# A change to a kernel

A Trainium2 kernel in raw Bass. Each change is traced through the code before it is run; then its result is given, and at the end why.

## The inputs

From the reference program:

~~~python
D_MODEL = 1024
BATCH = 1
SEQ = 256
DEPTH = 1
DEC_BATCH = 8
DEC_SEQ = 1
PAST_LEN = 2048
PAGE_SIZE = 128
C_CONF = D_MODEL
CONF_GROUPS = 16
K_CONF = 31
D_INNER = D_MODEL
SSM_HEAD_DIM = 64
N_SSM_HEADS = D_INNER // SSM_HEAD_DIM
N_SSM_GROUPS = 4
D_STATE = 128
K_SSM = 4
CHUNK = 128
CONV_DIM = D_INNER + 2 * N_SSM_GROUPS * D_STATE
D_MIX = C_CONF + D_INNER
IN_COLS = 2 * C_CONF + D_INNER + CONV_DIM + N_SSM_HEADS
N_EXPERT_GROUPS = 4
EXPERTS_PER_GROUP = 4
N_EXPERTS = N_EXPERT_GROUPS * EXPERTS_PER_GROUP
TOP_K = 2
D_FF_EXPERT = D_MODEL // 2
PLE_DIM = 256
EPS = 1e-6
kernel_name = 'hybrid_conv_ssd_hmoe_step'
~~~

The reference program's inputs, by name, type and shape:

~~~text
x_prompt: float32 [1, 256, 1024]
x_sample: float32 [8, 1, 1024]
p_prompt: float32 [1, 1, 256, 256]
p_sample: float32 [1, 8, 1, 256]
state_conf_conv: float32 [1, 8, 30, 1024]
state_ssm_conv: float32 [1, 8, 3, 2048]
state_ssm: float32 [1, 8, 16, 64, 128]
g_mix: float32 [1, 1024]
w_in: float32 [1, 1024, 5136]
conf_dw_w: float32 [1, 31, 1024]
conf_dw_b: float32 [1, 1024]
conf_ln_g: float32 [1, 1024]
conf_ln_b: float32 [1, 1024]
ssm_conv_w: float32 [1, 4, 2048]
ssm_conv_b: float32 [1, 2048]
dt_bias: float32 [1, 16]
a_log: float32 [1, 16]
d_skip: float32 [1, 16]
ssm_norm_g: float32 [1, 1024]
w_out: float32 [1, 2048, 1024]
g_ffn: float32 [1, 1024]
w_rg: float32 [1, 1024, 4]
b_rg: float32 [1, 4]
w_re: float32 [1, 1024, 16]
b_re: float32 [1, 16]
w_gate_e: float32 [1, 16, 1024, 512]
w_up_e: float32 [1, 16, 1024, 512]
w_down_e: float32 [1, 16, 512, 1024]
g_ple: float32 [1, 1024]
w_ple_gate: float32 [1, 1024, 1024]
w_ple: float32 [1, 256, 1024]
g_final: float32 [1024]
~~~

## The kernel

This version passes the check below. Parts that the changes do not touch are left out, as marked.

~~~python
from contextlib import ExitStack
import numpy as np
import concourse.bass as bass
from concourse import mybir
ALU = mybir.AluOpType
ACT = mybir.ActivationFunctionType
AX = mybir.AxisListType
F32 = mybir.dt.float32
I32 = mybir.dt.int32
P = 128
D = 1024
KD = D // P
NPR = 256
NSM = 8
T = NPR + NSM
KC = 31
KS = 4
NH = 16
HD = 64
NG = 4
NX = 16
Q = 128
NE = 16
CAP = 64
MAXQ = -(-T // CAP)
PAIRS = NE // 2
FF = 512
EPS = 1e-6
SLOT = 2048
MIXR = 4
MOER = 12
# ... lines 32 to 41 stand in the diff
_at = 0
for _n, _w in (("g_mix", 8), ("conv_b", 8), ("ln_g", 8), ("ln_b", 8), ("ssm_g", 8), ("g_ffn", 8), ("g_ple", 8),
# ... lines 44 to 46 left out
NPRM = _at
def build(nc, xT, pT, w_in, w_dt, w_out, w_moe, w_router, b_router, w_pleg, w_ple, params, hparams,
          conf_s, ssm_s, state_s, yT, conf_p_out, ssm_p_out, h_p_out, conf_s_out, ssm_s_out, h_s_out):
    with ExitStack() as ctx:
        def sb(name, shape, dt=F32):
            return ctx.enter_context(nc.sbuf_tensor(name, shape, dt))
        def sem(name):
            return ctx.enter_context(nc.semaphore(name))
        ring = sb("ring", [P, MOER, SLOT])
        h = sb("h", [P, KD, T])
        u = sb("u", [P, KD, T])
        prm = sb("prm", [P, NPRM])
        ident = sb("ident", [P, P])
        mean_k = sb("mean_k", [P, P])
# ... lines 61 to 66 stand in the diff
        xraw_s = sb("xraw_s", [P, NX, KS, NSM])
        xbc = sb("xbc", [P, NX, T])
        btok = sb("btok", [P, 2, NG, P])
        hst = sb("hst", [P, D])
        cbm = sb("cbm", [P, 2, NG, P])
        mexp = sb("mexp", [P, 2, 4, P])
# ... lines 73 to 79 stand in the diff
        htok = sb("htok", [P, 6, NH])
        chd = sb("chd", [P, KD, 16])
        dtx = sb("dtx", [P, KD, NSM])
        wdt = sb("wdt", [P, KD, NH])
        scratch = ring[:, MIXR:MOER, :].rearrange("p a b -> p (a b)")
# ... lines 85 to 90 stand in the diff
        xdt = x0[:, 0:2 * D].rearrange("p (c n) -> p c n", c=2)
        xdec = x0[:, 2 * D:4 * D].rearrange("p (c n) -> p c n", c=2)
        a0 = xbc[:, :, :].rearrange("p a b -> p (a b)")
# ... lines 94 to 105 left out
        before = c0[:, 896:1024]
# ... lines 107 to 117 left out
        tot = r0[:, 510:526]
# ... lines 119 to 128 stand in the diff
        SC = [7, 2]
# ... lines 130 to 137 stand in the diff
        stat_ready = sem("stat_ready")
        rs_ready = sem("rs_ready")
        u_ready = sem("u_ready")
        proj_ready = sem("proj_ready")
        proj_evac = sem("proj_evac")
        glu_ready = sem("glu_ready")
# ... lines 144 to 147 left out
        conv_done = sem("conv_done")
        conv_s_done = sem("conv_s_done")
        xconv_done = sem("xconv_done")
        xbc_ready = sem("xbc_ready")
        ln_mean = sem("ln_mean")
        ln_xc = sem("ln_xc")
        ln_sq = sem("ln_sq")
        ln_var = sem("ln_var")
        ln_rs = sem("ln_rs")
        ln_n = sem("ln_n")
        a_out_ready = sem("a_out_ready")
# ... lines 159 to 170 left out
        dif_ready = sem("dif_ready")
        exp_ready = sem("exp_ready")
        ea_ready = sem("ea_ready")
# ... lines 174 to 177 left out
        y_ready = sem("y_ready")
        hp_done = sem("hp_done")
# ... lines 180 to 186 left out
        y_s_ready = sem("y_s_ready")
        ycat_ready = sem("ycat_ready")
        gsq_ready = sem("gsq_ready")
# ... lines 190 to 195 stand in the diff
            ("conf_p", "ssm_p", "h_p", "conf_s", "ssm_s", "h_s", "y")]
# ... lines 197 to 202 stand in the diff
        pos_psum = sem("pos_psum")
# ... lines 204 to 217 left out
        ytok_ready = sem("ytok_ready")
# ... lines 219 to 227 stand in the diff
        h_ple = sem("h_ple")
        yo_ready = sem("yo_ready")
        block = ctx.enter_context(nc.Block())
        @block.sync
        def _(sp):
# ... lines 233 to 240 stand in the diff
                src = w_in[n] if n < NWIN else w_out[n - NWIN]
                sp.dma_start(ring[:, n % MIXR, :], src).then_inc(mix_loaded[n % MIXR], 16)
            last_user = {n % MIXR: n for n in range(NWIN + NWOUT)}
            for j in range(MOER):
                s = MOE_SLOT[j]
# ... lines 246 to 252 stand in the diff
                    sp.wait_ge(snew_ready, KD)
                else:
                    sp.wait_ge(out_h_s, 16 * KD)
                    sp.wait_ge(y_s_ready, KD)
                sp.dma_start(ring[:, s, :], w_moe[0, j]).then_inc(moe_loaded[j], 16)
# ... lines 258 to 261 left out
            sp.wait_ge(routes, 1)
            end = sp.value_load(nsteps[0:1, 0:1], min_val=PAIRS, max_val=PAIRS * MAXQ)
            with sp.If(end > PAIRS):
                with sp.Fori(PAIRS, end, PAIRS) as first:
                    with sp.Fori(0, PAIRS) as pair:
# ... lines 267 to 276 stand in the diff
        def _(pool):
# ... lines 278 to 290 left out
            pool.dma_start(glu_s[:, :, 0:KC - 1, :], conf_s).then_inc(in_cs, 16)
            pool.dma_start(xraw_s[:, :, 0:KS - 1, :], ssm_s).then_inc(in_ss, 16)
            pool.dma_start(state, state_s).then_inc(in_st, 16)
            def new_states(i):
                pool.wait_ge(outer_ready, i + 1)
# ... lines 296 to 308 stand in the diff
                    pool.dma_start(ssm_s_out, xraw_s[:, :, 1:, :]).then_inc(out_ssm_s, 16)
# ... lines 310 to 312 left out
            pool.wait_ge(glu_ready, KD)
            pool.dma_start(conf_p_out, glu[:, :, NPR:]).then_inc(out_conf_p, 16)
            pool.dma_start(conf_s_out, glu_s[:, :, 1:, :]).then_inc(out_conf_s, 16)
            for i in range(2, KD):
# ... lines 317 to 326 stand in the diff
            g.iota(iota_s, [[1, P]], base=0, channel_multiplier=0, allow_small_or_imprecise_dtypes=True)
            g.iota(iota4, [[1, 4]], base=0, channel_multiplier=0, allow_small_or_imprecise_dtypes=True)\
                .then_inc(pool_self, 1)
# ... lines 330 to 338 stand in the diff
            n_self = [0]
            def link(ins):
# ... lines 341 to 359 stand in the diff
            act.wait_ge(dt_act, 1)
            a.activation(hs[:, 1, :], hs[:, 0, :], ACT.Abs).then_inc(dt_act, 1)
            act.wait_ge(dt_act, 2)
            a.activation(hs[:, 1, :], hs[:, 1, :], ACT.Exp, scale=-1.0).then_inc(dt_act, 1)
            a.activation(hp[:, 1:2], hp[:, 1:2], ACT.Exp).then_inc(dt_act, 1)
            def evacuate(s):
                kind, i = W_IN_ORDER[s]
                if kind == "g" and i >= 2:
                    act.wait_ge(glu_ready, i - 1)
                for q in range(2):
                    n = 2 * s + q
                    bank = n % 4 if s < NEARLY else n % 2
                    act.wait_ge(proj_ready, n + 1)
                    if kind == "g":
                        ins = a.activation(asg[:, q, i % 2, :], ps[:, bank, 0:T], ACT.Sigmoid if q else ACT.Copy)
                    elif kind == "x":
                        a.activation(xraw[:, 2 * i + q, KS - 1:], ps[:, bank, 0:NPR], ACT.Copy)
                        ins = a.activation(xraw_s[:, 2 * i + q, KS - 1, :], ps[:, bank, NPR:T], ACT.Copy)
# ... lines 378 to 386 stand in the diff
                        a.activation(hs[:, 4, c * Q:(c + 1) * Q], hs[:, 3, c * Q:(c + 1) * Q], ACT.Exp, scale=-1.0,
                                     bias=hs[:, 3, (c + 1) * Q - 1:(c + 1) * Q])
                    a.activation(hs[:, 4, NPR:T], hs[:, 5, NPR:T], ACT.Exp).then_inc(dt_act, 1)
            def exp_of(i):
                act.wait_ge(dif_ready, i + 1)
# ... lines 392 to 397 left out
            def decode(i):
# ... lines 399 to 406 left out
                for b in range(NSM):
                    ins = a.activation(outer[:, i % 2, b, :], ps[:, 2 + b // 4, (b % 4) * P:(b % 4 + 1) * P], ACT.Copy,
                                       scale=dtx[:, i, b:b + 1])
                ins.then_inc(outer_ready, 1)
            def keep_c(gr):
                act.wait_ge(cbc_psum, gr + 1)
                if gr >= 2:
                    act.wait_ge(y_s_ready, 2 * gr - 2)
# ... lines 415 to 421 stand in the diff
            act.wait_ge(xconv_done, NX // 2 + 1)
            a.activation(xbc[:, :, NPR:T], xbc[:, :, NPR:T], ACT.Silu).then_inc(xbc_ready, 1)
# ... lines 424 to 428 left out
            for i in range(2 * NG):
# ... lines 430 to 436 left out
                else:
# ... lines 438 to 458 stand in the diff
            a.activation(e2, t1, ACT.Exp).then_inc(r_act, 1)
            for t in range(2):
# ... lines 461 to 471 stand in the diff
                act.wait_ge(xg_psum, step + 1)
                a.activation(xg.rearrange("p (b c) n -> p b (c n)", b=2), ps[:, 5:7, :], ACT.Copy).then_inc(xg_ready, 1)
                act.wait_ge(hidt_psum, step)
                a.activation(hidt, ps[:, 2, :].rearrange("p (k n) -> p k n", k=4), ACT.Copy).then_inc(hidt_ready, 1)
# ... lines 476 to 493 stand in the diff
            tr = nc.tensor.transpose
            def mean_of(x, bank, w, n0=0, n=KD):
# ... lines 496 to 504 stand in the diff
                ins = mm(ps[0:NH, 7, 0:T], wdt[:, k, :], u[:, k, :], start=(k == 0), stop=(k == KD - 1))
            ins.then_inc(dt_ready, 1)
            def project(s):
                pe.wait_ge(mix_loaded[s % MIXR], 16 * (s // MIXR + 1))
                wv = ring[:, s % MIXR, :].rearrange("p (k n) -> p k n", k=KD)
# ... lines 510 to 516 stand in the diff
                    ins.then_inc(proj_ready, 1)
            def spread(i):
                c, gr = divmod(i, NG)
# ... lines 520 to 549 left out
            def spread_rows(m, gr, out_sem):
                if m == 12:
                    pe.wait_ge(outer_ready, 2 * gr + 2)
                elif gr:
                    pe.wait_ge(cbc_ready, gr)
# ... lines 555 to 557 left out
                for b in range(NSM):
# ... lines 559 to 565 stand in the diff
                for c in range(2):
# ... lines 567 to 597 left out
            for i in range(2 * NG):
# ... lines 599 to 603 left out
                else:
# ... lines 605 to 636 stand in the diff
                for k in range(KD):
                    ins = mm(ps[0:tn, 7, 20 * t:20 * t + 20], u[:, k, t0:t0 + tn], wr[:, k, :],
# ... lines 639 to 656 left out
            def gather():
                for c in range(KD):
                    for t, (_, tn) in enumerate(TOK):
# ... lines 660 to 666 stand in the diff
            end = pe.value_load(nsteps[0:1, 1:2], min_val=PAIRS + 1, max_val=PAIRS * MAXQ + 1)
# ... lines 668 to 673 stand in the diff
                        for k in range(4):
                            for e in range(2):
# ... lines 676 to 678 left out
                                wv = ring[:, MOE_SLOT[j], :].rearrange("p (k n) -> p k n", k=4)
# ... lines 680 to 711 left out
# ... lines 712 to 738 stand in the diff
            n_self = [0]
            def link(ins):
                n_self[0] += 1
                ins.then_inc(dve_self, 1)
                dve.wait_ge(dve_self, n_self[0])
            def mark(ins):
# ... lines 745 to 757 stand in the diff
# ... lines 758 to 791 left out
            def decode_conv(j):
                dve.wait_ge(glu_ready, j + 1)
                pr = prod[:, 0:KC * NSM].rearrange("p (k b) -> p k b", k=KC)
                link(v.tensor_tensor(pr, glu_s[:, j], cw[:, j * KC:(j + 1) * KC].unsqueeze(2).to_broadcast([P, KC, NSM]),
                                     ALU.mult))
                link(v.tensor_reduce(cat[:, j, NPR:T], pr.rearrange("p k b -> p b k"), AX.X, ALU.add))
                v.tensor_scalar(cat[:, j, NPR:T], cat[:, j, NPR:T], par("conv_b", j), None, ALU.add)\
                    .then_inc(conv_s_done, 1)
# ... lines 800 to 818 left out
            def conv(j, k0, k1):
# ... lines 820 to 830 stand in the diff
                    if k < 2:
                        ins = v.tensor_scalar(acc, src, w, None if q else par("conv_b", j), ALU.mult,
                                              *(() if q else (ALU.add,)))
                    else:
                        dve.wait_ge(dve_self, at_tap[q])
                        ins = v.scalar_tensor_tensor(out=acc, in0=src, scalar=w, in1=acc, op0=ALU.mult, op1=ALU.add)
                    at_tap[q] = mark(ins)
# ... lines 838 to 851 stand in the diff
            v.tensor_tensor(hs[:, E, 0:NPR], hs[:, DT, 0:NPR], hs[:, DEC, 0:NPR], ALU.mult).then_inc(hrow_ready, 1)
# ... lines 853 to 908 left out
            def decode(i):
# ... lines 910 to 919 left out
                v.scalar_tensor_tensor(out=cat[:, 8 + i, NPR:T], in0=xbc[:, i, NPR:T], scalar=par("d_skip", i),
                                       in1=cat[:, 8 + i, NPR:T], op0=ALU.mult, op1=ALU.add).then_inc(y_s_ready, 1)
            dve.wait_ge(xbc_ready, NX // 2 + 1)
# ... lines 923 to 964 stand in the diff
# ... lines 965 to 1021 left out
            link(v.tensor_scalar(nr, mc, float(CAP), None, ALU.is_gt))
# ... lines 1023 to 1028 stand in the diff
                    ins = v.tensor_scalar(sel[:, t, :], iota_s, gs1[:, t, :], None, ALU.is_equal)
# ... lines 1030 to 1035 left out
            dve.wait_ge(m_out_ready, KD)
            link(make_sel())
# ... lines 1038 to 1044 stand in the diff
            dve.wait_ge(routes, 1)
            end = dve.value_load(nsteps[0:1, 1:2], min_val=PAIRS + 1, max_val=PAIRS * MAXQ + 1)
            steps = dve.value_load(nsteps[0:1, 0:1], min_val=PAIRS, max_val=PAIRS * MAXQ)
            with dve.Fori(1, end) as step:
# ... lines 1049 to 1066 left out
                for c in range(KD):
                    dve.wait_ge(sc_psum[c % 2], 4 * step - 3 + c // 2)
                    v.tensor_tensor(h[:, c, :], h[:, c, :], ps[:, SC[c % 2], 0:T], ALU.add).then_inc(sc_added[c % 2], 1)
            dve.wait_ge(sc_added[0], 4 * steps + 1)
            dve.wait_ge(sc_added[1], 4 * steps + 1)
# ... lines 1072 to 1080 stand in the diff
    f = lambda a: np.asarray(a)
# ... lines 1082 to 1084 left out
    def slots(w, k, n):
        w = f(w)
        return w.reshape(k, P, w.shape[1] // n, n).transpose(2, 1, 0, 3).reshape(-1, P, k * n)
# ... lines 1088 to 1095 left out
    prm = [col(x["g_mix"], 8), col(x["conf_dw_b"], 8), col(x["conf_ln_g"], 8), col(x["conf_ln_b"], 8),
           col(x["ssm_norm_g"], 8), col(x["g_ffn"], 8), col(x["g_ple"], 8), col(x["g_final"], 8),
           col(np.repeat(f(x["d_skip"])[0], HD), 8), col(x["ssm_conv_b"], 16),
           feat(f(x["conf_dw_w"])[0], 8).reshape(P, -1), feat(f(x["ssm_conv_w"])[0], 16).reshape(P, -1)]
    rows = lambda a, b: np.concatenate([f(a).reshape(NPR, -1), f(b).reshape(NSM, -1)], axis=0)
    ar = {
        "xT": feat(rows(x["x_prompt"], x["x_sample"]), KD),
# ... lines 1103 to 1114 stand in the diff
        "ssm_s": feat(f(x["state_ssm_conv"])[0].transpose(1, 0, 2), NX),
# ... lines 1116 to 1144 left out
~~~

## The check

Each version is built for the chip and then run in the instruction-level simulator with its race detector on. The run must end, and the outputs must be finite and agree with the reference within bounds. A version can fail by a data race, a semaphore race, a deadlock, NaN or inf, wrong values, a read of memory that it has not written, or a refusal by the build. The simulator fills memory that was never written with NaN and refuses most reads of bytes that still belong to an earlier tile. The race detector takes semaphore waits and drains, with what follows from them, as order. Queue order serves between TensorE's matmuls and transposes, except in the row-tile case below; on another engine it does not order a compute instruction's write after an earlier compute instruction's read, whatever the distance. It also counts as data races, when nothing orders them, two engines on one PSUM bank and 32-partition quadrant, reads included; two matmuls from different row tiles of one tiling mode into one bank and quadrant; and two Pool instructions in which different Q7 cores both read or both write the same 16 partitions, the cores being counted from each operand's start partition. A wait on an engine's compute instruction covers its earlier compute instructions. Most reads of SBUF or PSUM bytes last written under another tensor's name are refused, padding included.

## Change 1, to the kernel above

~~~diff
--- before.py
+++ after.py
@@ -32,10 +32,11 @@
 NWIN = 20
 NWOUT = 8
 MOE_SLOT = [8, 4, 5, 6, 7, 9, 10, 11, 0, 1, 2, 3]
-W_IN_ORDER = [(kind, i) for g in range(4) for kind, i in (("g", g), ("x", 2 * g), ("x", 2 * g + 1))] + \
-             [("g", g) for g in range(4, 8)] + [("z", i) for i in range(4)]
-NEARLY = 12
+W_IN_ORDER = [(c[0], int(c[1])) for c in "g0 x0 x1 g1 x2 x3 g2 g3 x4 x5 g4 x6 x7 g5 g6 g7 z0 z1 z2 z3".split()]
+NEARLY = 13
 SLOT_AFTER = {0: 14, 2: 15, 4: 16, 5: 17, 6: 18, 7: 19}
+POOL_CONV = 2
+NORM_BANK = [None, 4, 0, 4, 4]
 AT = {ki: n for n, ki in enumerate(W_IN_ORDER)}
 TOK = [(0, 128), (128, 128), (256, 8)]
 PRM = {}
@@ -61,6 +62,7 @@
         mean_g = sb("mean_g", [P, P])
         causal = sb("causal", [P, P])[:, :]
         eps = sb("eps", [P, 1])
+        warm = sb("warm", [P, 12])
         glu = sb("glu", [P, KD, KC - 1 + NPR])
         cat = sb("cat", [P, 2 * KD, T])
         xraw = sb("xraw", [P, NX, KS - 1 + NPR])
@@ -73,7 +75,6 @@
         ea = sb("ea", [P, 4, P])
         prod = sb("prod", [P, 256])
         asg = sb("asg", [P, 2, 2, T])
-        lnv = asg[:, :, :, :].rearrange("p a b n -> p (a b) n")
         cdec = sb("cdec", [P, 4])
         hp = sb("hp", [NH, 2])
         hs = sb("hs", [NH, 6, T])
@@ -85,6 +86,8 @@
         state = scratch[:, 0:8192].rearrange("p (j b n) -> p j b n", j=KD, b=NSM)
         outer = scratch[:, 8192:10240].rearrange("p (q b n) -> p q b n", q=2, b=NSM)
         glu_s = scratch[:, 10240:12224].rearrange("p (j k b) -> p j k b", j=KD, k=KC)
+        part = outer[:, :, :, :].rearrange("p q b n -> p q (b n)")
+        part_sum = scratch[:, 14336:14336 + 4 * NPR]
         zs = scratch[:, 12224:12224 + KD * T].rearrange("p (j n) -> p j n", j=KD)
         cbc = scratch[:, 14336:16384].rearrange("p (q b n) -> p q b n", q=2, b=NSM)
         x0 = xraw[:, :, :].rearrange("p a b -> p (a b)")
@@ -119,10 +122,13 @@
         mc = r0[:, 526:527]
         nr = r0[:, 527:528]
         iota4 = r0[:, 528:532]
-        nsteps = sb("nsteps", [P, 2], I32)
-        pt = cat[:, 8:10, :]
-        sg = cat[:, 10:12, :]
+        nsteps = sb("nsteps", [P, 3], I32)
+        pt = btok[:, :, :, :].rearrange("p c g n -> p (c g n)")[:, 0:2 * T].rearrange("p (k n) -> p k n", k=2)
+        w_ple_k = [hst[:, :], cbm[:, :, :, :].rearrange("p c g n -> p (c g n)")]
+        pw = cat[:, 8:16, :]
+        sg = a0[:, 0:4 * T].rearrange("p (q n) -> p q n", q=4)
         yo = cat[:, 0:8, :]
+        sq2 = x0[:, 0:KD * T].rearrange("p (j n) -> p j n", j=KD)
         ps = ctx.enter_context(nc.psum_tensor("ps", [P, 8, 512], F32))
         XT = [2, 3, 5, 6]
         BC = [4, 7]
@@ -130,8 +136,9 @@
         def par(name, i=0, n=None):
             a, w = PRM[name]
             return prm[:, a + i:a + i + (1 if n is None else n)]
-        in_x, in_prm, in_h, in_dt, in_cs, in_ss, in_st, in_wr, in_p = [sem("in_" + n) for n in
-            ("x", "prm", "hparams", "wdt", "conf_s", "ssm_s", "state", "router", "ple")]
+        in_x = [sem(f"in_x{i}") for i in range(2)]
+        in_prm, in_h, in_dt, in_cs, in_ss, in_st, in_wr, in_p = [sem("in_" + n) for n in
+            ("prm", "hparams", "wdt", "conf_s", "ssm_s", "state", "router", "ple")]
         consts = sem("consts")
         mix_loaded = [sem(f"mix_loaded{i}") for i in range(MIXR)]
         sq_ready = sem("sq_ready")
@@ -190,6 +197,7 @@
         gstat = sem("gstat")
         grs = sem("grs")
         m_out_ready = sem("m_out_ready")
+        out_used = sem("out_used")
         o_psum = sem("o_psum")
         o_added = sem("o_added")
         out_conf_p, out_ssm_p, out_h_p, out_conf_s, out_ssm_s, out_h_s, out_y = [sem("out_" + n) for n in
@@ -197,6 +205,7 @@
         log_psum = sem("log_psum")
         utok_psum = sem("utok_psum")
         utok_ready = sem("utok_ready")
+        utok_last = sem("utok_last")
         r_dve = sem("r_dve")
         r_act = sem("r_act")
         assigned = sem("assigned")
@@ -219,9 +228,16 @@
         sc_psum = [sem(f"sc_psum{q}") for q in range(2)]
         sc_added = [sem(f"sc_added{q}") for q in range(2)]
         selw_parts = sem("selw_parts")
+        part_ready = sem("part_ready")
+        part_used = sem("part_used")
+        pconv_done = sem("pconv_done")
+        g_root = sem("g_root")
+        ln_root = sem("ln_root")
+        pw_psum = sem("pw_psum")
+        pw_ready = sem("pw_ready")
         gs_moved = sem("gs_moved")
         sel_half = sem("sel_half")
-        ple_loaded = sem("ple_loaded")
+        ple_loaded = [sem(f"ple_loaded{i}") for i in range(4)]
         gate_psum = sem("gate_psum")
         gate_sig = sem("gate_sig")
         gate_mul = sem("gate_mul")
@@ -233,8 +249,12 @@
             def read(n):
                 if n < NWIN:
                     sp.wait_ge(proj_ready, 2 * n + 2)
+                elif n < NWIN + NWOUT // 2:
+                    sp.wait_ge(out_used, n - NWIN + 1)
                 else:
-                    sp.wait_ge(o_psum, n - NWIN + 1)
+                    sp.wait_ge(o_psum, 2 * (n - NWIN - NWOUT // 2) + 2)
+            for i in range(2):
+                sp.dma_start(h[:, 4 * i:4 * i + 4, :], xT[:, 4 * i:4 * i + 4, :]).then_inc(in_x[i], 16)
             for n in range(NWIN + NWOUT):
                 if n >= MIXR:
                     read(n - MIXR)
@@ -246,7 +266,7 @@
                 if s < MIXR:
                     read(last_user[s])
                 elif s >= 9:
-                    sp.wait_ge(ycat_ready, 1)
+                    sp.wait_ge(ycat_ready, NG)
                     sp.wait_ge(out_conf_s, 16)
                     sp.wait_ge(y_s_ready, KD)
                 elif s == 8:
@@ -267,10 +287,13 @@
                         for j in range(MOER):
                             sp.wait_ge(moe_used[j], first + pair)
                             sp.dma_start(ring[:, MOE_SLOT[j], :], w_moe[pair, j]).then_inc(moe_loaded[j], 16)
-            for i in range(5):
+            for i in range(4):
                 sp.wait_ge(moe_used[i], end)
-                sp.dma_start(ring[:, MOE_SLOT[i], :], w_pleg[i] if i < 4 else w_ple).then_inc(ple_loaded, 16)
-            sp.wait_ge(out_y, 16 * KD)
+                sp.dma_start(ring[:, MOE_SLOT[i], :], w_pleg[i]).then_inc(ple_loaded[i], 16)
+            for j in range(0, KD, 2):
+                sp.wait_ge(yo_ready, j + 2)
+                sp.dma_start(yT[:, j:j + 2], yo[:, j:j + 2]).then_inc(out_y, 16)
+            sp.wait_ge(out_y, 16 * KD // 2)
             for s, n in ((out_conf_p, 1), (out_ssm_p, 1), (out_h_p, 1), (out_conf_s, 1), (out_ssm_s, 1), (out_h_s, KD)):
                 sp.wait_ge(s, 16 * n)
         @block.gpsimd
@@ -296,13 +319,30 @@
                 g.tensor_tensor(state[:, i], state[:, i], outer[:, i % 2], ALU.add).then_inc(snew_ready, 1)
                 pool.wait_ge(snew_ready, i + 1)
                 pool.dma_start(h_s_out[:, i], state[:, i]).then_inc(out_h_s, 16)
+            def add_part(q):
+                n = min(4, KC - 4 * q) * NPR
+                pool.wait_ge(part_ready, q + 1)
+                if q > 1:
+                    pool.wait_ge(part_used, q - 1)
+                g.tensor_tensor(part_sum[:, 0:n], part_sum[:, 0:n], part[:, q % 2, 0:n], ALU.add).then_inc(part_used, 1)
             pool.wait_ge(in_cs, 16)
             for j in range(KD):
                 pool.wait_ge(proj_evac, 2 * AT["g", j] + 2)
                 g.tensor_tensor(glu[:, j, KC - 1:], asg[:, 0, j % 2, 0:NPR], asg[:, 1, j % 2, 0:NPR], ALU.mult)
                 g.tensor_tensor(glu_s[:, j, KC - 1, :], asg[:, 0, j % 2, NPR:T], asg[:, 1, j % 2, NPR:T],
                                 ALU.mult).then_inc(glu_ready, 1)
-                if j == 3:
+                if j == POOL_CONV:
+                    for q in range(1, 4):
+                        add_part(q)
+                if j == POOL_CONV + 1:
+                    for q in range(4, 8):
+                        add_part(q)
+                    for n in (2 * NPR, NPR):
+                        pool.wait_ge(part_used, 7 + (n == NPR))
+                        out = part_sum[:, 0:n] if n > NPR else cat[:, POOL_CONV, 0:NPR]
+                        g.tensor_tensor(out, part_sum[:, 0:n], part_sum[:, n:2 * n], ALU.add)\
+                            .then_inc(part_used if n > NPR else pconv_done, 1)
+                if j == 4:
                     pool.wait_ge(proj_evac, 2 * NEARLY)
                     pool.dma_start(ssm_p_out, xraw[:, :, NPR:]).then_inc(out_ssm_p, 16)
                     pool.wait_ge(in_ss, 16)
@@ -317,10 +357,14 @@
                 new_states(i)
             pool.wait_ge(hp_done, NG)
             pool.dma_start(h_p_out, hst[:, :]).then_inc(out_h_p, 16)
-            pool.wait_ge(m_out_ready, KD)
+            pool.wait_ge(ln_n, 4)
             pool.wait_ge(out_conf_p, 16)
             pool.dma_start(wr, w_router).then_inc(in_wr, 16)
             pool.dma_start(br, b_router).then_inc(in_wr, 16)
+            pool.wait_ge(out_h_p, 16)
+            pool.dma_start(pt, pT).then_inc(in_p, 16)
+            for k in range(2):
+                pool.dma_start(w_ple_k[k], w_ple[k]).then_inc(in_p, 16)
             g.memset(ones, 1.0)
             g.memset(before, 1.0)
             g.memset(r0[:, 0:528], 0.0)
@@ -330,9 +374,6 @@
             pool.wait_ge(pool_self, 2)
             g.affine_select(out=before, in_=before, compare_op=ALU.is_gt, fill=0.0, base=0,
                             pattern=[[1, P]], channel_multiplier=-1).then_inc(consts, 1)
-            for j in range(KD):
-                pool.wait_ge(yo_ready, j + 1)
-                pool.dma_start(yT[:, j], yo[:, j]).then_inc(out_y, 16)
         @block.scalar
         def _(act):
             a = nc.scalar
@@ -341,19 +382,25 @@
                 n_self[0] += 1
                 ins.then_inc(act_self, 1)
                 act.wait_ge(act_self, n_self[0])
-            act.dma_start(h[:, :, :], xT).then_inc(in_x, 16)
             act.dma_start(prm[:, :], params).then_inc(in_prm, 16)
             act.dma_start(wdt[:, :, :], w_dt).then_inc(in_dt, 16)
             act.dma_start(hp[:, :], hparams).then_inc(in_h, 16)
-            act.wait_ge(in_x, 16)
-            a.activation(cat[:, 0:8, :], h[:, :, :], ACT.Square).then_inc(sq_ready, 1)
-            def inv_root(i, bank, wait_sem, out_sem, n=1):
-                act.wait_ge(wait_sem, i)
-                act.wait_ge(consts, 1)
-                link(a.activation(lnv[:, 0:n, :], ps[:, bank:bank + n, 0:T], ACT.Ln, bias=eps[:, 0:1]))
-                a.activation(ps[:, bank:bank + n, 0:T], lnv[:, 0:n, :], ACT.Exp, scale=-0.5).then_inc(out_sem, 1)
-                act.wait_ge(out_sem, i)
-            inv_root(1, 4, stat_ready, rs_ready)
+            n_warm = [0]
+            def load_table(func):
+                a.activation(warm[:, n_warm[0]:n_warm[0] + 1], eps[:, 0:1], func)
+                n_warm[0] += 1
+            def square(i, c, out):
+                a.activation(out[:, c, :], h[:, c, :], ACT.Square).then_inc(sq_ready, 1)
+            def root(i):
+                act.wait_ge(stat_ready, i)
+                o = ps[:, NORM_BANK[i], 0:T]
+                a.activation(o, o, ACT.Sqrt, bias=eps[:, 0:1]).then_inc(rs_ready, 1)
+            act.wait_ge(consts, 1)
+            load_table(ACT.Sqrt)
+            for c in range(KD):
+                act.wait_ge(in_x[c // 4], 16)
+                square(1, c, cat)
+            root(1)
             act.wait_ge(dt_ready, 1)
             act.wait_ge(in_h, 16)
             a.activation(hs[:, 0, :], ps[0:NH, 7, 0:T], ACT.Identity, bias=hp[:, 0:1]).then_inc(dt_act, 1)
@@ -378,9 +425,26 @@
                     else:
                         ins = a.activation(zs[:, 2 * i + q, :], ps[:, bank, 0:T], ACT.Silu)
                     ins.then_inc(proj_evac, 1)
+            def products(q):
+                act.wait_ge(glu_ready, POOL_CONV + 1)
+                act.wait_ge(in_prm, 16)
+                if q >= 3:
+                    act.wait_ge(part_used, q - 2)
+                for k in range(4 * q, min(4 * q + 4, KC)):
+                    dst = part[:, q % 2] if q else part_sum
+                    src, w = glu[:, POOL_CONV, k:k + NPR], par("conv_w", POOL_CONV * KC + k)
+                    out = dst[:, (k - 4 * q) * NPR:(k - 4 * q + 1) * NPR]
+                    if k == 0:
+                        ins = a.activation(out, src, ACT.Identity, scale=w, bias=par("conv_b", POOL_CONV))
+                    else:
+                        ins = a.activation(out, src, ACT.Copy, scale=w)
+                ins.then_inc(part_ready, 1)
             act.wait_ge(pool_self, 1)
+            batches = {6: (0,), 7: (1, 2), 8: (3, 4), 9: (5, 6), 10: (7,)}
             for s in range(NEARLY):
                 evacuate(s)
+                for q in batches.get(s, ()):
+                    products(q)
                 if s == 5:
                     act.wait_ge(dt_dve, 1)
                     for c in range(2):
@@ -415,7 +479,6 @@
                 a.activation(cbc[:, gr % 2].rearrange("p (a b) n -> p a (b n)", a=2), ps[:, 2:4, :], ACT.Copy)\
                     .then_inc(cbc_ready, 1)
             evacuate(NEARLY)
-            evacuate(NEARLY + 1)
             for m in range(0, NX, 2):
                 act.wait_ge(xconv_done, m // 2 + 1)
                 a.activation(xbc[:, m:m + 2, 0:NPR], xbc[:, m:m + 2, 0:NPR], ACT.Silu).then_inc(xbc_ready, 1)
@@ -438,21 +501,31 @@
                     keep_c(i // 2)
                 if i in SLOT_AFTER:
                     evacuate(SLOT_AFTER[i])
+            load_table(ACT.Sqrt)
+            for gr in range(NG):
+                act.wait_ge(ycat_ready, gr + 1)
+                a.activation(u[:, 2 * gr:2 * gr + 2, :], cat[:, 8 + 2 * gr:10 + 2 * gr, :], ACT.Square)\
+                    .then_inc(gsq_ready, 1)
+            for gr in range(NG):
+                act.wait_ge(gstat, gr + 1)
+                o = ps[:, 3 + gr, 0:T]
+                a.activation(o, o, ACT.Sqrt, bias=eps[:, 0:1]).then_inc(g_root, 1)
             act.wait_ge(ln_xc, 1)
             act.wait_ge(out_conf_p, 16)
             a.activation(glu[:, :, 0:T], cat[:, 0:8, :], ACT.Square).then_inc(ln_sq, 1)
-            inv_root(1, 2, ln_var, ln_rs)
-            act.wait_ge(ln_n, 1)
+            act.wait_ge(ln_var, 1)
+            a.activation(ps[:, 7, 0:T], ps[:, 7, 0:T], ACT.Sqrt, bias=eps[:, 0:1]).then_inc(ln_root, 1)
+            load_table(ACT.Silu)
             for j in range(KD):
+                act.wait_ge(ln_n, j // 2 + 1)
                 a.activation(cat[:, j, :], cat[:, j, :], ACT.Silu, scale=par("ln_g", j), bias=par("ln_b", j))\
                     .then_inc(a_out_ready, 1)
-            act.wait_ge(ycat_ready, 1)
-            a.activation(u[:, :, :], cat[:, 8:16, :], ACT.Square).then_inc(gsq_ready, 1)
-            inv_root(1, 0, gstat, grs, n=NG)
-            act.wait_ge(o_added, KD)
-            a.activation(cat[:, 0:8, :], h[:, :, :], ACT.Square).then_inc(sq_ready, 1)
-            inv_root(2, 4, stat_ready, rs_ready)
-            act.dma_start(pt, pT).then_inc(in_p, 16)
+            load_table(ACT.Sqrt)
+            for c in range(KD):
+                act.wait_ge(o_added, c + 1)
+                square(2, c, sq2)
+            root(2)
+            load_table(ACT.Exp)
             act.wait_ge(r_dve, 1)
             a.activation(gexp, gd, ACT.Exp).then_inc(r_act, 1)
             act.wait_ge(r_dve, 2)
@@ -461,11 +534,15 @@
                 act.wait_ge(utok_psum, t + 1)
                 a.activation(utok[:, t, :].rearrange("p (b n) -> p b n", b=2), ps[:, 2 * t:2 * t + 2, :], ACT.Copy)\
                     .then_inc(utok_ready, 1)
+            for j in range(KD):
+                act.wait_ge(pw_psum, j + 1)
+                a.activation(pw[:, j, :], ps[:, 7 * (j % 2), 0:T], ACT.Copy).then_inc(pw_ready, 1)
+            load_table(ACT.Silu)
             act.wait_ge(xg_psum, 1)
             a.activation(xg.rearrange("p (b c) n -> p b (c n)", b=2), ps[:, 5:7, :], ACT.Copy).then_inc(xg_ready, 1)
             act.wait_ge(routes, 1)
             end = act.value_load(nsteps[0:1, 1:2], min_val=PAIRS + 1, max_val=PAIRS * MAXQ + 1)
-            steps = act.value_load(nsteps[0:1, 0:1], min_val=PAIRS, max_val=PAIRS * MAXQ)
+            before_last = act.value_load(nsteps[0:1, 2:3], min_val=4 * PAIRS - 2, max_val=4 * PAIRS * MAXQ - 2)
             with act.Fori(1, end) as step:
                 act.wait_ge(gate_done, step)
                 a.activation(silu_e, ps[:, 0, :], ACT.Silu).then_inc(silu_ready, 1)
@@ -476,18 +553,26 @@
                 act.wait_ge(down_done, step)
                 a.activation(ysb.rearrange("p (b c) n -> p b (c n)", b=2), ps[:, 3:5, :], ACT.Copy)\
                     .then_inc(ytok_ready, 1)
-            act.wait_ge(sc_added[0], 4 * steps + 1)
-            act.wait_ge(sc_added[1], 4 * steps + 1)
-            a.activation(cat[:, 0:8, :], h[:, :, :], ACT.Square).then_inc(sq_ready, 1)
-            inv_root(3, 4, stat_ready, rs_ready)
+            load_table(ACT.Sqrt)
+            for c in range(KD):
+                act.wait_ge(sc_added[c % 2], before_last + c // 2)
+                square(3, c, cat)
+            root(3)
+            load_table(ACT.Sigmoid)
             for j in range(KD):
                 act.wait_ge(gate_psum, j + 1)
-                if j >= 2:
-                    act.wait_ge(h_ple, j - 1)
-                a.activation(sg[:, j % 2, :], ps[:, j % 2, 0:T], ACT.Sigmoid).then_inc(gate_sig, 1)
+                if j >= 4:
+                    act.wait_ge(gate_mul, j - 3)
+                    act.wait_ge(h_ple, j - 3)
+                a.activation(sg[:, j % 4, :], ps[:, j % 4, 0:T], ACT.Sigmoid).then_inc(gate_sig, 1)
+                if j == KD - 1:
+                    load_table(ACT.Sqrt)
+                if j:
+                    act.wait_ge(h_ple, j)
+                    square(4, j - 1, cat)
             act.wait_ge(h_ple, KD)
-            a.activation(cat[:, 0:8, :], h[:, :, :], ACT.Square).then_inc(sq_ready, 1)
-            inv_root(4, 4, stat_ready, rs_ready)
+            square(4, KD - 1, cat)
+            root(4)
         @block.tensor
         def _(pe):
             mm = nc.tensor.matmul
@@ -496,9 +581,14 @@
                 for k in range(n):
                     ins = mm(ps[:, bank, 0:T], w[:, :], x[:, n0 + k, 0:T], start=(k == 0), stop=(k == n - 1))
                 return ins
+            def mean_square(i, x, c):
+                pe.wait_ge(sq_ready, KD * (i - 1) + c + 1)
+                ins = mm(ps[:, NORM_BANK[i], 0:T], mean_k[:, :], x[:, c, :], start=(c == 0), stop=(c == KD - 1))
+                if c == KD - 1:
+                    ins.then_inc(stat_ready, 1)
             pe.wait_ge(consts, 1)
-            pe.wait_ge(sq_ready, 1)
-            mean_of(cat, 4, mean_k).then_inc(stat_ready, 1)
+            for c in range(KD):
+                mean_square(1, cat, c)
             pe.wait_ge(in_dt, 16)
             for k in range(KD):
                 pe.wait_ge(u_ready, k + 1)
@@ -510,7 +600,7 @@
                 for q in range(2):
                     n = 2 * s + q
                     if n >= 4:
-                        pe.wait_ge(proj_evac, n - 3 if s <= NEARLY else n - 1)
+                        pe.wait_ge(proj_evac, n - 3 if s < NEARLY else n - 1)
                     for k in range(KD):
                         ins = mm(ps[:, n % (4 if s < NEARLY else 2), 0:T], wv[:, k, q * P:(q + 1) * P], u[:, k, :],
                                  start=(k == 0), stop=(k == KD - 1))
@@ -559,7 +649,7 @@
                     ins = mm(ps[:, 2 + b // 4, (b % 4) * P:(b % 4 + 1) * P],
                              xbc[:, m + gr, NPR + b:NPR + b + 1].to_broadcast([P, P]), ident[:, :], start=True, stop=True)
                 ins.then_inc(out_sem, 1)
-            for s in range(NEARLY + 2):
+            for s in range(NEARLY + 1):
                 project(s)
             pe.wait_ge(hrow_ready, 1)
             for v, row in enumerate((2, 1, 0)):
@@ -605,32 +695,43 @@
                     spread_rows(12, i // 2, cbc_psum)
                 if i in SLOT_AFTER:
                     project(SLOT_AFTER[i])
-            pe.wait_ge(conv_done, KD)
+            pe.wait_ge(conv_done, KD - 1)
+            pe.wait_ge(pconv_done, 1)
             pe.wait_ge(conv_s_done, KD)
+            pe.wait_ge(ea_ready, NG)
+            pe.wait_ge(dif_ready, 2 * NG)
+            mean_of(cat, 7, mean_k).then_inc(ln_mean, 1)
             pe.wait_ge(cbc_ready, NG)
-            mean_of(cat, 2, mean_k).then_inc(ln_mean, 1)
-            pe.wait_ge(ln_sq, 1)
-            mean_of(glu, 2, mean_k).then_inc(ln_var, 1)
-            pe.wait_ge(gsq_ready, 1)
-            pe.wait_ge(ln_n, 1)
+            pe.wait_ge(y_ready, 2 * NG)
+            pe.wait_ge(hp_done, NG)
+            for gr in range(NG):
+                pe.wait_ge(gsq_ready, gr + 1)
+                mean_of(u, 3 + gr, mean_g, n0=2 * gr, n=2).then_inc(gstat, 1)
+            def w_out_half(n, hf):
+                s = NWIN + 4 * hf + n // 2
+                pe.wait_ge(mix_loaded[s % MIXR], 16 * (s // MIXR + 1))
+                wv = ring[:, s % MIXR, :].rearrange("p (k n) -> p k n", k=KD)
+                for k in range(KD):
+                    if n == 0:
+                        pe.wait_ge(a_out_ready if hf else m_out_ready, k + 1)
+                    ins = mm(ps[:, n, 0:T], wv[:, k, (n % 2) * P:(n % 2 + 1) * P], cat[:, 8 * (1 - hf) + k, :],
+                             start=(hf == 0 and k == 0), stop=(hf == 1 and k == KD - 1))
+                    if k == KD - 1 and n % 2 and hf == 0:
+                        ins.then_inc(out_used, 1)
+                return ins
             pe.wait_ge(proj_evac, 2 * NWIN)
-            for gr in range(NG):
-                ins = mean_of(u, gr, mean_g, n0=2 * gr, n=2)
-            ins.then_inc(gstat, 1)
             for n in range(KD):
-                s = NWIN + n
-                pe.wait_ge(mix_loaded[s % MIXR], 16 * (s // MIXR + 1))
-                if n == 0:
-                    pe.wait_ge(a_out_ready, KD)
-                    pe.wait_ge(m_out_ready, KD)
-                if n >= 4:
-                    pe.wait_ge(o_added, n - 3)
-                wv = ring[:, s % MIXR, :].rearrange("p (k n) -> p k n", k=16)
-                for k in range(16):
-                    ins = mm(ps[:, 4 + n % 4, 0:T], wv[:, k, :], cat[:, k, :], start=(k == 0), stop=(k == 15))
-                ins.then_inc(o_psum, 1)
-            pe.wait_ge(sq_ready, 2)
-            mean_of(cat, 4, mean_k).then_inc(stat_ready, 1)
+                if n == KD - 1:
+                    pe.wait_ge(ln_n, 4)
+                w_out_half(n, 0)
+                if n == 2:
+                    pe.wait_ge(ln_sq, 1)
+                    mean_of(glu, 7, mean_k).then_inc(ln_var, 1)
+            for n in range(KD + 2):
+                if n < KD:
+                    w_out_half(n, 1).then_inc(o_psum, 1)
+                if n >= 2:
+                    mean_square(2, sq2, n - 2)
             pe.wait_ge(in_wr, 32)
             pe.wait_ge(u_ready, 2 * KD)
             for t, (t0, tn) in enumerate(TOK):
@@ -660,7 +761,18 @@
                         ins = mm(ps[:, 5 + c // 4, (c % 4) * P:(c % 4 + 1) * P], utok[0:tn, t, c * P:(c + 1) * P],
                                  sel[0:tn, t, :], start=(t == 0), stop=(t == 2))
                 ins.then_inc(xg_psum, 1)
-            pe.wait_ge(utok_ready, 3)
+            pe.wait_ge(in_p, 16 * 3)
+            pe.wait_ge(assigned, 1)
+            pe.wait_ge(utok_ready, 1)
+            for j in range(KD):
+                if j >= 2:
+                    pe.wait_ge(pw_ready, j - 1)
+                for k in range(2):
+                    ins = mm(ps[:, 7 * (j % 2), 0:T], w_ple_k[k][:, j * P:(j + 1) * P], pt[:, k, :], start=(k == 0),
+                             stop=(k == 1))
+                ins.then_inc(pw_psum, 1)
+            pe.wait_ge(utok_ready, 2)
+            pe.wait_ge(utok_last, 1)
             pe.wait_ge(sel_ready, 1)
             gather()
             pe.wait_ge(routes, 1)
@@ -668,6 +780,7 @@
             steps = pe.value_load(nsteps[0:1, 0:1], min_val=PAIRS, max_val=PAIRS * MAXQ)
             with pe.Fori(1, end) as step:
                 pe.wait_ge(xg_ready, step)
+                pe.wait_ge(pw_ready, KD)
                 pe.wait_ge(selt_ready, step)
                 for gu in range(2):
                     for hf in range(2):
@@ -712,27 +825,24 @@
                 for c in range(KD):
                     pe.wait_ge(sc_added[c % 2], 4 * step - 3 + c // 2)
                     mm(ps[:, SC[c % 2], 0:T], ysb[:, c, :], selt, start=True, stop=True).then_inc(sc_psum[c % 2], 1)
-            pe.wait_ge(sq_ready, 3)
             pe.wait_ge(ytok_ready, steps)
-            mean_of(cat, 4, mean_k).then_inc(stat_ready, 1)
-            pe.wait_ge(ple_loaded, 16 * 5)
-            pe.wait_ge(in_p, 16)
+            for c in range(KD):
+                mean_square(3, cat, c)
             pe.wait_ge(sc_added[1], 4 * steps + 1)
-            wp = ring[:, MOE_SLOT[4], :].rearrange("p (k n) -> p k n", k=2)
             for j in range(KD):
-                if j >= 2:
-                    pe.wait_ge(gate_mul, j - 1)
-                for k in range(2):
-                    mm(ps[:, 2 + j % 2, 0:T], wp[:, k, j * P:(j + 1) * P], pt[:, k, :], start=(k == 0), stop=(k == 1))
-                if j == 0:
-                    pe.wait_ge(u_ready, 3 * KD)
+                pe.wait_ge(ple_loaded[j // 2], 16)
+                if j >= 4:
+                    pe.wait_ge(gate_sig, j - 3)
                 wv = ring[:, MOE_SLOT[j // 2], :].rearrange("p (k n) -> p k n", k=KD)
                 for k in range(KD):
-                    ins = mm(ps[:, j % 2, 0:T], wv[:, k, (j % 2) * P:(j % 2 + 1) * P], u[:, k, :],
+                    pe.wait_ge(u_ready, 2 * KD + k + 1)
+                    ins = mm(ps[:, j % 4, 0:T], wv[:, k, (j % 2) * P:(j % 2 + 1) * P], u[:, k, :],
                              start=(k == 0), stop=(k == KD - 1))
                 ins.then_inc(gate_psum, 1)
-            pe.wait_ge(sq_ready, 4)
-            mean_of(cat, 4, mean_k).then_inc(stat_ready, 1)
+                if j >= 3:
+                    mean_square(4, cat, j - 3)
+            for c in range(KD - 3, KD):
+                mean_square(4, cat, c)
         @block.vector
         def _(dve):
             v = nc.vector
@@ -745,13 +855,16 @@
                 n_self[0] += 1
                 ins.then_inc(dve_self, 1)
                 return n_self[0]
-            def normed(out, gain, i, out_sem, wait=True):
+            def normed(out, gain, i, out_sem):
+                rs = ps[:, NORM_BANK[i], 0:T]
                 dve.wait_ge(rs_ready, i)
+                link(v.reciprocal(rs, rs))
                 for j in range(KD):
-                    v.scalar_tensor_tensor(out=out[:, j, :], in0=h[:, j, :], scalar=par(gain, j), in1=ps[:, 4, 0:T],
+                    v.scalar_tensor_tensor(out=out[:, j, :], in0=h[:, j, :], scalar=par(gain, j), in1=rs,
                                            op0=ALU.mult, op1=ALU.mult).then_inc(out_sem, 1)
             dve.wait_ge(in_prm, 16)
-            dve.wait_ge(in_x, 16)
+            dve.wait_ge(in_x[0], 16)
+            dve.wait_ge(in_x[1], 16)
             normed(u, "g_mix", 1, u_ready)
             X, E, DT, ACS, DEC, A = range(6)
             dve.wait_ge(dt_act, 4)
@@ -820,11 +933,11 @@
                 if k0 == 0:
                     dve.wait_ge(glu_ready, j + 1)
                     if j:
-                        dve.wait_ge(conv_done, j)
+                        dve.wait_ge(conv_done, j - (j > POOL_CONV))
                     if j > 4:
                         dve.wait_ge(conv_s_done, j)
-                    if j > 5:
-                        dve.wait_ge(y_s_ready, 2 * (j - 5))
+                    if j > 6:
+                        dve.wait_ge(y_s_ready, 2 * (j - 6))
                 for k in range(k0, k1):
                     src, w, q = glu[:, j, k:k + NPR], par("conv_w", j * KC + k), k % 2
                     acc = prod[:, :] if q else cat[:, j, 0:NPR]
@@ -838,14 +951,14 @@
                 if k1 == KC:
                     dve.wait_ge(dve_self, at_tap[0])
                     v.tensor_tensor(cat[:, j, 0:NPR], cat[:, j, 0:NPR], prod[:, :], ALU.add).then_inc(conv_done, 1)
-            for q in range(4):
-                conv(q, 0, KC)
+            for q, j in enumerate((0, 1, 3, 4)):
+                conv(j, 0, KC)
                 conv_x(4 * q)
                 conv_x(4 * q + 2)
             dve.wait_ge(conv_done, 4)
             decode_conv_x()
             dve.wait_ge(xconv_done, 9)
-            for j in range(4):
+            for j in range(5):
                 decode_conv(j)
                 dve.wait_ge(conv_s_done, j + 1)
             dve.wait_ge(dt_act, 5)
@@ -923,42 +1036,54 @@
             v.tensor_tensor(dtx[:, :, :], xbc[:, 0:KD, NPR:T], chd[:, :, 0:8], ALU.mult).then_inc(dtx_ready, 1)
             difference(0)
             for i in range(2 * NG):
-                j = 4 + i // 2
+                j = 5 + i // 2
                 cuts = [0, 8, 16] if i % 2 == 0 else [16, 24, KC]
                 if i == NG:
                     dve.wait_ge(st_ready, NG)
                 if i + 1 < 2 * NG:
                     difference(i + 1)
-                conv(j, cuts[0], cuts[1])
+                if j < KD:
+                    conv(j, cuts[0], cuts[1])
                 spread_done(i)
-                conv(j, cuts[1], cuts[2])
+                if j < KD:
+                    conv(j, cuts[1], cuts[2])
                 take(i)
                 if i % 2:
-                    dve.wait_ge(conv_done, j + 1)
-                    decode_conv(j)
+                    if j < KD:
+                        dve.wait_ge(conv_done, j)
+                        decode_conv(j)
                     if i >= 3:
-                        dve.wait_ge(conv_s_done, j + 1)
+                        dve.wait_ge(conv_s_done, min(j + 1, KD))
                         decode(i - 3)
                         decode(i - 2)
+            def gate_y(gr):
+                dve.wait_ge(y_s_ready, 2 * gr + 2)
+                v.tensor_tensor(cat[:, 8 + 2 * gr:10 + 2 * gr, :], cat[:, 8 + 2 * gr:10 + 2 * gr, :],
+                                zs[:, 2 * gr:2 * gr + 2, :], ALU.mult).then_inc(ycat_ready, 1)
+            dve.wait_ge(proj_evac, 2 * NWIN)
+            dve.wait_ge(y_ready, 2 * NG)
+            for gr in range(3):
+                gate_y(gr)
             decode(6)
             decode(7)
-            dve.wait_ge(y_s_ready, KD)
+            gate_y(3)
             dve.wait_ge(ln_mean, 1)
             v.tensor_tensor(cat[:, 0:8, :], cat[:, 0:8, :],
-                            ps[:, 2, 0:T].unsqueeze(1).to_broadcast([P, KD, T]), ALU.subtract).then_inc(ln_xc, 1)
-            dve.wait_ge(proj_evac, 2 * NWIN)
-            v.tensor_tensor(cat[:, 8:16, :], cat[:, 8:16, :], zs, ALU.mult).then_inc(ycat_ready, 1)
-            dve.wait_ge(ln_rs, 1)
-            v.tensor_tensor(cat[:, 0:8, :], cat[:, 0:8, :],
-                            ps[:, 2, 0:T].unsqueeze(1).to_broadcast([P, KD, T]), ALU.mult).then_inc(ln_n, 1)
-            dve.wait_ge(ycat_ready, 1)
-            dve.wait_ge(grs, 1)
-            for j in range(KD):
-                v.scalar_tensor_tensor(out=cat[:, 8 + j, :], in0=cat[:, 8 + j, :], scalar=par("ssm_g", j),
-                                       in1=ps[:, j // 2, 0:T], op0=ALU.mult, op1=ALU.mult).then_inc(m_out_ready, 1)
+                            ps[:, 7, 0:T].unsqueeze(1).to_broadcast([P, KD, T]), ALU.subtract).then_inc(ln_xc, 1)
+            for gr in range(NG):
+                dve.wait_ge(g_root, gr + 1)
+                link(v.reciprocal(ps[:, 3 + gr, 0:T], ps[:, 3 + gr, 0:T]))
+                for j in (2 * gr, 2 * gr + 1):
+                    v.scalar_tensor_tensor(out=cat[:, 8 + j, :], in0=cat[:, 8 + j, :], scalar=par("ssm_g", j),
+                                           in1=ps[:, 3 + gr, 0:T], op0=ALU.mult, op1=ALU.mult).then_inc(m_out_ready, 1)
+            dve.wait_ge(ln_root, 1)
+            link(v.reciprocal(ps[:, 7, 0:T], ps[:, 7, 0:T]))
+            for j in range(0, KD, 2):
+                v.tensor_tensor(cat[:, j:j + 2, :], cat[:, j:j + 2, :],
+                                ps[:, 7, 0:T].unsqueeze(1).to_broadcast([P, 2, T]), ALU.mult).then_inc(ln_n, 1)
             for n in range(KD):
                 dve.wait_ge(o_psum, n + 1)
-                v.tensor_tensor(h[:, n, :], h[:, n, :], ps[:, 4 + n % 4, 0:T], ALU.add).then_inc(o_added, 1)
+                v.tensor_tensor(h[:, n, :], h[:, n, :], ps[:, n, 0:T], ALU.add).then_inc(o_added, 1)
             dve.wait_ge(o_added, KD)
             normed(u, "g_ffn", 2, u_ready)
             dve.wait_ge(consts, 2)
@@ -1023,6 +1148,7 @@
             for r in range(2, MAXQ):
                 link(v.scalar_tensor_tensor(out=nr, in0=mc, scalar=float(CAP * r), in1=nr, op0=ALU.is_gt, op1=ALU.add))
             v.tensor_scalar(nsteps[:, 0:1], nr, float(PAIRS), float(PAIRS), ALU.mult, ALU.add)
+            v.tensor_scalar(nsteps[:, 2:3], nr, 4.0 * PAIRS, 4.0 * PAIRS - 2, ALU.mult, ALU.add)
             v.tensor_scalar(nsteps[:, 1:2], nr, float(PAIRS), float(PAIRS + 1), ALU.mult, ALU.add).then_inc(routes, 1)
             def make_sel():
                 for t in range(3):
@@ -1038,7 +1164,7 @@
             add_sel().then_inc(sel_ready, 1)
             dve.wait_ge(utok_psum, 3)
             v.tensor_copy(utok[0:NSM, 2, :].rearrange("p (b n) -> p b n", b=2), ps[0:NSM, 4:6, :])\
-                .then_inc(utok_ready, 1)
+                .then_inc(utok_last, 1)
             dve.sem_inc(sc_added[0], 1)
             dve.sem_inc(sc_added[1], 1)
             dve.sem_inc(selt_ready, 1)
@@ -1072,9 +1198,9 @@
             normed(u, "g_ple", 3, u_ready)
             for j in range(KD):
                 dve.wait_ge(gate_sig, j + 1)
-                v.tensor_tensor(sg[:, j % 2, :], sg[:, j % 2, :], ps[:, 2 + j % 2, 0:T], ALU.mult).then_inc(gate_mul, 1)
+                v.tensor_tensor(sg[:, j % 4, :], sg[:, j % 4, :], pw[:, j, :], ALU.mult).then_inc(gate_mul, 1)
                 dve.wait_ge(gate_mul, j + 1)
-                v.tensor_tensor(h[:, j, :], h[:, j, :], sg[:, j % 2, :], ALU.add).then_inc(h_ple, 1)
+                v.tensor_tensor(h[:, j, :], h[:, j, :], sg[:, j % 4, :], ALU.add).then_inc(h_ple, 1)
             dve.wait_ge(h_ple, KD)
             normed(yo, "g_final", 4, yo_ready)
 def _layout(x):
@@ -1103,12 +1229,12 @@
         "pT": feat(rows(x["p_prompt"], x["p_sample"]), 2),
         "w_in": slots(np.concatenate([by_kind[kind][:, i] for kind, i in W_IN_ORDER], axis=1), KD, 256),
         "w_dt": f(dt).reshape(KD, P, NH).transpose(1, 0, 2),
-        "w_out": slots(f(x["w_out"])[0], 16, P),
+        "w_out": np.concatenate([slots(f(x["w_out"])[0][half], KD, 256) for half in (slice(D, None), slice(0, D))]),
         "w_moe": np.concatenate([gu, down], axis=1),
         "w_router": np.concatenate([f(x["w_rg"])[0], f(x["w_re"])[0]], axis=1).reshape(KD, P, 20).transpose(1, 0, 2),
         "b_router": np.broadcast_to(np.concatenate([f(x["b_rg"])[0], f(x["b_re"])[0]]), (P, 20)),
         "w_pleg": slots(f(x["w_ple_gate"])[0], KD, 256),
-        "w_ple": slots(f(x["w_ple"])[0], 2, D)[0],
+        "w_ple": f(x["w_ple"])[0].reshape(2, P, D),
         "params": np.concatenate(prm, axis=1),
         "hparams": np.stack([f(x["dt_bias"])[0], f(x["a_log"])[0]], axis=1),
         "conf_s": feat(f(x["state_conf_conv"])[0].transpose(1, 0, 2), KD),
~~~

### Trace

1. Hunks in order.
   - Constants: `W_IN_ORDER` reordered, `NEARLY` 13, `POOL_CONV` 2, `NORM_BANK`.
   - Buffers: `warm` added, `lnv` removed; `part` over `outer`, `part_sum` over the first half of `cbc`; `nsteps` three wide; `pt` in `btok`, `w_ple_k` in `hst` and `cbm`, `pw` in `cat[8:16]`, `sg` in `xbc`, `sq2` in `xraw`.
   - Semaphores: `in_x` and `ple_loaded` split; `out_used`, `utok_last`, `part_*`, `pconv_done`, `g_root`, `ln_root`, `pw_*` added.
   - SP: loads h, reads w_out in halves, stores y in pairs.
   - Pool: adds convolution products of channel 2, loads pt and w_ple.
   - ACT: Sqrt roots, warm-ups, `products`, per-chunk squares.
   - PE: chunked mean squares, w_out in two halves over eight banks, early PLE product, four gate banks.
   - DVE: reciprocals, shifted convolutions, `gate_y`, chunked `ln_n`, third `nsteps` column.
   - Layout: w_out and w_ple.

2. Input order. g0 to g7 stand at 0, 3, 6, 7, 10, 13, 14, 15 and z at 16 to 19; x0 to x7 all lie below 13. That makes 20 slots. PE projects s=0..13, and `SLOT_AFTER` gives 14..19. At s=13, n=26 takes bank 0 and waits `proj_evac` 25, the evacuation of n=24. n=27 waits 26. Banks 2 and 3 (n=22, 23) are free by then.

3. Pool convolution, deadlock question. ACT runs batch 0 after s=6, 1 and 2 after s=7, 3 and 4 after s=8, 5 and 6 after s=9, 7 after s=10. `products(3)` waits `part_used` 1, given by `add_part(1)` on `part_ready` 2. `products(6)` waits 4, given by `add_part(4)` in Pool's j=3 block, which needs `proj_evac` 16 (s=7) and `part_ready` 5. `products(7)` waits 5, given by `add_part(5)`. `evacuate(10)` for g4 waits `glu_ready` 3, incremented before the j=2 block. No cycle appears. Seven adds give `part_used` 7, the fold gives 8, and the last fold waits 8. Batch 7 has 3 taps, 768 elements, on both sides. All 31 taps and the bias are covered.

4. Does a later `outer` or `cbc` write race with Pool's reads of `part` and `part_sum`? ACT's decode needs dtx, whose `dtx_ready` follows DVE's `conv(4)`, which waits `glu_ready` 5. Pool increments that after the j=3 block in its order, and a wait covers earlier Pool compute instructions. ACT's exact wait in lines 399-406 is left out, but dtx is written only there, so its read must be ordered. Closed. ACT's later overwrite of glu follows `pconv_done`, `ln_mean`, `ln_xc`, so its own product reads are ordered too.

5. DVE convolution counts. The order is 0, 1, 3, 4, then 5, 6, 7. `conv_done` waits for j=3 are 2, for 4 are 3, for 5 are 4, for 7 are 6; the total is 7, as PE waits. `decode_conv(j)` waits `conv_done` j: for j=5, five convolutions are done. prod reuse at j=7 (i=4) waits `y_s_ready` 2, after decode(0) and (1) at i=3. At i=7, j=8, `min(j+1, KD)` is 8. `gate_y(2)` waits `y_s_ready` 6 after decode(5); `gate_y(3)` waits 8 after decode(7). Satisfiable.

6. Norm banks before w_out. LN mean goes to bank 7 after `ea_ready` NG and `dif_ready` 8. Group means go to 3..6 after `cbc_ready`, `y_ready`, `hp_done`. DVE's reciprocal is in place with one PSUM input, and `link` orders its reader. w_out bank 0 starts after `proj_evac` 40. At n=0 PE waits all eight `m_out_ready`, so banks 3..6 are free before n=3. The glu variance in bank 7 follows `ln_sq`, which follows DVE's mean read. n=7 waits `ln_n` 4, the last read of bank 7. ACT yields `g_root` before it waits `ln_xc`; DVE yields `ln_xc` before it waits `g_root`. No cycle.

7. Open accumulation groups: each bank holds one w_out group across both halves. Bank 7 carries another, finished before its w_out start. Bank 0 takes `mean_square(2)` after square c=0, after `o_added` 1, so both the group and DVE's read are finished. The `has_written` rule of the Trainium skill's PSUM page is respected.

8. w_out ring. Loads 24..27 wait `out_used` 1..4, given at n=1, 3, 5, 7 of the first half. Final readers 24..27 give `o_psum` 2, 4, 6, 8. Host order: rows D onward first, matching `cat[8+k]` at hf=0. Four slots of 256 columns per half, eight in all.

9. Pool's later loads. Pool waits `ln_n` 4, which in DVE order follows every `m_out_ready`, so earlier memsets are not advanced. hst is protected by `out_h_p`; btok and cbm readers finish before `y_ready` and `hp_done`. Three DMAs give `in_p` 48, as waited. `before` sits in `c0`, whose base is in left-out lines, so its distance from cbm cannot be checked.

10. PLE product in banks 0 and 7. Bank 0: `utok_ready` 1 covers ACT's copy. Bank 7: logits are read by DVE before `assigned`. The bank of `pos_psum` is left out; if it were 7, DVE's read could collide. This stays open. Each reuse waits `pw_ready` j-1, and the expert loop waits 8. The utok split gives each semaphore one engine.

11. Last step squares. `sc_added` starts at 1, +4 per step. After chunk c of the last step it is 1+4(steps-1)+c//2+1 = 4*steps-2+c//2. nr=0 gives steps 8 and 30 in column 2; the factor is 32 per nr. It is written before the `routes` increment on DVE. The squares overlap the last matmuls reading ysb and selt, whose places are left out. The mean itself uses bank 4 after `ytok_ready` steps, away from SC banks 7 and 2.

12. PLE tail. Gate banks 0..3: bank 2 is freed by `sc_added[1]`, bank 3 by `ytok_ready`. Reuse at j=4 waits `gate_sig` 1. At j=3 PE wants square(4,0), made at ACT's j=1 with gate 2 already given. At j=7 it wants square c=4, from ACT's j=5. No cycle. Bank 4 was read by normed(3), all covered by `u_ready` 24 at j=0. sg slot reuse waits `h_ple` j-3. pw is covered by `gate_sig`. y is stored in four DMAs, 64.

13. Operands. Nine `load_table` calls fit 12 columns; eps is set before `consts` 1. Copy takes a pointer scale as `decode` already does, and the biased tap uses Identity. sqrt then reciprocal equals the old exp(-0.5 ln) within rounding. SBUF grows by about 52 bytes beside views.

14. Forecast: no fault follows from the printed lines. The riskiest new access is `products` and `add_part` over `outer` and `cbc`, closed by `dve.wait_ge(glu_ready, j + 1)` at conv(4). Doubt remains over the unseen `pos_psum` bank, `c0`, and ysb against cat. A race would be the likeliest failure.

Verdict before the run: it passes the check (chance of passing: 72 in 100).

### Result

The version passed the check.

## Why change 1 passed

A near version failed with a semaphore race:

~~~text
SemaphoreRace: DVE (I-3581) increments semaphore 183:utok_ready from 2 to 3 and is not ordered after PE (I-1999)'s wait for it >= 1, which can be met by Activation (I-921) (incremented it to 1) and also by this update: on hardware the wait may pass after either.
~~~

From that version to this one:

~~~diff
--- before.py
+++ after.py
@@ -206,4 +206,5 @@
         utok_psum = sem("utok_psum")
         utok_ready = sem("utok_ready")
+        utok_last = sem("utok_last")
         r_dve = sem("r_dve")
         r_act = sem("r_act")
@@ -771,5 +772,6 @@
                              stop=(k == 1))
                 ins.then_inc(pw_psum, 1)
-            pe.wait_ge(utok_ready, 3)
+            pe.wait_ge(utok_ready, 2)
+            pe.wait_ge(utok_last, 1)
             pe.wait_ge(sel_ready, 1)
             gather()
@@ -1163,5 +1165,5 @@
             dve.wait_ge(utok_psum, 3)
             v.tensor_copy(utok[0:NSM, 2, :].rearrange("p (b n) -> p b n", b=2), ps[0:NSM, 4:6, :])\
-                .then_inc(utok_ready, 1)
+                .then_inc(utok_last, 1)
             dve.sem_inc(sc_added[0], 1)
             dve.sem_inc(sc_added[1], 1)
~~~

The easiest place to break is the early PLE product. PE now writes PSUM bank 0 there, after `pe.wait_ge(utok_ready, 1)`. That wait must mean that ACT's first copy out of `ps[:, 2 * t:2 * t + 2, :]`, banks 0 and 1, has finished.

In the near version DVE's copy of the third token block also incremented `utok_ready`. It waits for `utok_psum` 3 and, in the printed lines, for neither of ACT's copies. The message names the conflict: DVE's increment from 2 to 3 is not ordered after PE's wait for >= 1, which ACT's increment or DVE's can meet. Had DVE's come first, PE could write bank 0 while ACT was still reading it; that order was not run.

The passing version gives DVE its own semaphore, `.then_inc(utok_last, 1)`. Only ACT's two in-order copies raise `utok_ready`, so 1 means t=0 is out and 2 means both are. Before `gather()`, PE waits for `utok_ready` 2 and `utok_last` 1, which together replace the old 3.

The rule comes from the message and the check: a wait must not be one that different unordered increments can meet. The old single wait for the total of 3 needed all three increments; the intermediate wait for 1 created the ambiguity.

On a chip. No chip run of this version is shown, and a pass in the simulator leaves that open.

The trace in hindsight. Step 10 decided it: "The utok split gives each semaphore one engine", beside "`utok_ready` 1 covers ACT's copy". It did not spell out that DVE's increment could have met the wait for 1, and the forecast named the Pool convolution as the riskiest access instead. Steps 4, 9, 10 and 11 leaned on left-out lines: the decode wait, the base of `c0`, the bank behind `pos_psum`, and the places of ysb and selt. The pass shows that the checker found no race in any of them; it does not show which bank or address they use.

To carry over. When a change adds a wait for an intermediate value of a semaphore that was awaited only at its total, list every increment of it, DMAs of one engine included; if an unordered one can supply the lower count, give it its own semaphore or order it after that wait.
